# A change to a kernel

A Trainium2 kernel in Tile for eight cores. Each change is traced through the code before it is run; then its result is given, and at the end why.

## The inputs

From the reference program:

~~~python
D_MODEL = 1024
BATCH = 1
SEQ = 256
DEPTH = 2
GRID_W = 64
CTX_LEN = 256
EPS = 1e-6
ROPE_THETA = 10000.0
Q_BLOCK = 128
N_MOD = 6
CHUNK = 128
A_GROUPS = 4
A_WIDTH = 512
A_HEAD = A_WIDTH // A_GROUPS
B_WIDTH = 512
POOL_WINDOWS = (2, 4, 8, 16)
B_GROUP = B_WIDTH // len(POOL_WINDOWS)
AB_IN = 2 * A_WIDTH + B_WIDTH
AB_OUT = A_WIDTH + B_WIDTH
HEAD_DIM = 64
C_HEADS = 8
C_KV_HEADS = 2
C_Q = C_HEADS * HEAD_DIM
C_KV = C_KV_HEADS * HEAD_DIM
D_HEADS = 8
D_NOPE = 64
D_ROPE = 32
D_V = 64
Q_RANK = 384
KV_RANK = 256
OFF_KC = C_Q
OFF_VC = OFF_KC + C_KV
OFF_CQ = OFF_VC + C_KV
OFF_CKV = OFF_CQ + Q_RANK
OFF_KR = OFF_CKV + KV_RANK
CD_IN = OFF_KR + D_ROPE
CD_OUT = C_HEADS * HEAD_DIM + D_HEADS * D_V
D_FF = 2816
N_EXPERTS = 8
TOP_K = 2
D_FF_EXPERT = 2816
kernel_name = "hybrid_diffusion_prefix_trunk"
_drawn_inputs = setup_float32
def setup_float32(seed: int = 0) -> dict:
    key = jax.random.key(0)
    ks = iter(jax.random.split(key, 32))
    n_even = (DEPTH + 1) // 2
    n_odd = DEPTH // 2
    D = D_MODEL
    def nrm(shape, scale):
        return scale * jax.random.normal(next(ks), shape, jnp.float32)
    def gain(shape):
        return 1.0 + 0.1 * jax.random.normal(next(ks), shape, jnp.float32)
    return {
        "x": nrm((BATCH, SEQ, D), 1.0),
        "c": nrm((BATCH, D), 1.0),
        "ctx": nrm((BATCH, CTX_LEN, D), 1.0),
        "c_ctx": nrm((D,), 1.0),
        "ada_w": nrm((DEPTH, D, N_MOD * D), D ** -0.5),
        "ada_b": nrm((DEPTH, N_MOD * D), 0.02),
        "ab_w_in": nrm((n_even, D, AB_IN), D ** -0.5),
        "a_v_gain": gain((n_even, A_WIDTH)),
        "a_w_s": nrm((n_even, A_GROUPS, CHUNK, CHUNK), CHUNK ** -0.5),
        "a_b_s": gain((n_even, A_GROUPS, CHUNK)),
        "b_w_pool": nrm((n_even, len(POOL_WINDOWS), B_GROUP, B_GROUP), B_GROUP ** -0.5),
        "b_scale": gain((n_even, B_WIDTH)),
        "ab_w_out": nrm((n_even, AB_OUT, D), AB_OUT ** -0.5),
        "ffn_w_gate": nrm((n_even, D, D_FF), D ** -0.5),
        "ffn_w_up": nrm((n_even, D, D_FF), D ** -0.5),
        "ffn_w_down": nrm((n_even, D_FF, D), D_FF ** -0.5),
        "cd_w_in": nrm((n_odd, D, CD_IN), D ** -0.5),
        "c_q_gain": gain((n_odd, HEAD_DIM)),
        "c_k_gain": gain((n_odd, HEAD_DIM)),
        "d_cq_gain": gain((n_odd, Q_RANK)),
        "d_ckv_gain": gain((n_odd, KV_RANK)),
        "d_w_uq": nrm((n_odd, Q_RANK, D_HEADS * (D_NOPE + D_ROPE)), Q_RANK ** -0.5),
        "d_w_ukv": nrm((n_odd, KV_RANK, D_HEADS * (D_NOPE + D_V)), KV_RANK ** -0.5),
        "cd_w_out": nrm((n_odd, CD_OUT, D), CD_OUT ** -0.5),
        "moe_router": nrm((n_odd, D, N_EXPERTS), D ** -0.5),
        "moe_w_gate": nrm((n_odd, N_EXPERTS, D, D_FF_EXPERT), D ** -0.5),
        "moe_w_up": nrm((n_odd, N_EXPERTS, D, D_FF_EXPERT), D ** -0.5),
        "moe_w_down": nrm((n_odd, N_EXPERTS, D_FF_EXPERT, D), D_FF_EXPERT ** -0.5),
        "final_gain": gain((D,)),
    }
def setup_float32(seed=0):
    import zlib
    import numpy as np
    out = dict(_drawn_inputs(seed))
    spreads = {}
    factors = {'c_q_gain': 8.0, 'c_k_gain': 7.016, 'd_cq_gain': 3.794}
    for name, (base, spread) in spreads.items():
        noise = np.random.default_rng([zlib.crc32(name.encode()), seed]).standard_normal(out[name].shape)
        drawn = base * np.exp(spread * noise) if base else spread * noise
        out[name] = __import__('jax').numpy.asarray(drawn.astype(out[name].dtype))
    for name, factor in factors.items():
        out[name] = (out[name] * factor).astype(out[name].dtype)
    return out
def setup_inputs():
    return {k: jnp.asarray(v).astype(jnp.bfloat16) for k, v in setup_float32(0).items()}
~~~

## The kernel

This version passes the check below. Parts that the changes do not touch are left out, as marked.

~~~python
import numpy as np
import concourse.bass as bass
# ... lines 3 to 8 stand in the diff
AX = mybir.AxisListType
G = [list(range(8))]
A8 = ("core_a", "core_b", "hbm")
EPS = 1e-6
NE = 8
FS = 352
MT = [(0, 128), (128, 128), (256, 96)]
def input_shard_spec():
    return {
        "ada_w": (None, None, A8),
        "ada_b": (None, A8),
        "a_w_s": (None, None, ("core_b", "hbm"), None),
        "a_b_s": (None, None, ("core_b", "hbm")),
        "ffn_w_gate": (None, None, A8),
        "ffn_w_up": (None, None, A8),
        "ffn_w_down": (None, A8, None),
        "moe_w_gate": (None, None, None, A8),
        "moe_w_up": (None, None, None, A8),
        "moe_w_down": (None, None, A8, None),
    }
def _pool_table():
    t = np.zeros((8, 96, 4, 64), np.float32)
    for r in range(8):
        s = 32 * r - 8
        for g, w in enumerate((2, 4, 8, 16)):
            for i in range(32):
# ... lines 35 to 57 left out
        out[r, :32, 128:160] = np.concatenate([cd[sl], cd[sl]], 1)
        out[r, :32, 160:192] = np.concatenate([-sd[sl], sd[sl]], 1)
        out[r, 32:, 0:64] = 1.0
        out[r, 32:, 128:160] = 1.0
    return out
def kernel(tc, ins, outs):
    nc = tc.nc
    V, S, T, P = nc.vector, nc.scalar, nc.tensor, nc.gpsimd
    c_pool = nc.inline_tensor(_pool_table(), name="c_pool")
    c_rope = nc.inline_tensor(_rope_table(), name="c_rope")
    tri = np.triu(np.ones((128, 128), np.float32), 1)
    c_mat = nc.inline_tensor(np.concatenate([np.eye(128, dtype=np.float32), tri], 1), name="c_mat")
    es = []
    def sbpool(name, **kw):
        p = tc.sbuf_pool(name=name, bufs=1, **kw)
        es.append(p)
        return p.__enter__()
    wp = sbpool("wts")
    pers = sbpool("pers")
    cur = [pers]
    def phase(name):
        if cur[0] is not pers:
            es.pop().__exit__(None, None, None)
        cur[0] = sbpool(name, reuse_waits="tile") if name else pers
    psp = tc.psum_pool(name="ps", bufs=8)
# ... lines 83 to 89 stand in the diff
        p, n = dst.shape[0], int(np.prod(dst.shape[1:]))
        nrs[0] += 1
        x, y, t = (at([p, n], F32, f"rsq{a}{nrs[0]}") for a in "xyt")
        V.tensor_scalar_add(x[:], src, EPS)
        V.tensor_single_scalar(y[:].bitcast(I32), x[:].bitcast(I32), 1, OP.logical_shift_right)
        V.tensor_scalar(y[:].bitcast(I32), y[:].bitcast(I32), -1.0, float(0x5F3759DF), OP.mult, OP.add)
        for i in range(2):
            V.scalar_tensor_tensor(t[:], y[:], -0.5, y[:], OP.mult, OP.mult)
            V.tensor_mul(t[:], t[:], x[:])
            V.scalar_tensor_tensor(dst if i else y[:], t[:], 1.5, y[:], OP.add, OP.mult)
    def wt(shape, off, name):
        return wp.tile(shape, BF, name=name, tag=name, offset=off)
    def at(shape, dt, name, **kw):
        return (pers if name in PERS else cur[0]).tile(shape, dt, name=name, tag=name, **kw)
# ... lines 104 to 109 stand in the diff
    ch = nc.s_assert_within(128 * (pid // 4), 0, 128)
    own = nc.s_assert_within(32 * pid, 0, 224)
    vrow = at([49, 128], BF, "vrow")
    def vload(a, b, src):
        ld(out=vrow[a:b, :], in_=src.rearrange("(k p) -> k p", p=128))
    vload(0, 8, ins["c"][0, :])
    vload(8, 16, ins["c_ctx"][:])
    cm32 = at([128, 256], F32, "cm32")
    ld(out=cm32[:], in_=c_mat[:])
    tx = at([128, 1024], BF, "tx")
    tcx = at([128, 1024], BF, "tcx")
    th = at([96, 1024], BF, "th")
    ld(out=tx[:], in_=xd[0, bass.ds(ch, 128), :])
    ld(out=tcx[:], in_=cd_[0, bass.ds(ch, 128), :])
    for v, src in enumerate((xd, cd_)):
        ld(out=th[48 * v:48 * v + 8, :], in_=src[0, bass.ds(pre, 8), :])
        ld(out=th[48 * v + 8:48 * v + 40, :], in_=src[0, bass.ds(own, 32), :])
        ld(out=th[48 * v + 40:48 * v + 48, :], in_=src[0, bass.ds(post, 8), :])
    GU = 11328
    DN = 6144
    w_ada0 = wt([128, 8, 768], 40960, "w_ada0")
    w_in = [wt([128, 8, 512], 8192 * i, f"w_in{i}") for i in range(3)]
    w_out = wt([128, 8, 1024], 24576, "w_out")
    w_fg = wt([128, 8, FS], 5 * GU, "w_fg")
    w_fu = wt([128, 8, FS], 5 * GU + 5632, "w_fu")
    w_fd = wt([128, 3, 1024], 6 * GU, "w_fd")
    w_ada1 = wt([128, 8, 768], 6 * GU + DN, "w_ada1")
    w_cd = wt([128, 8, 1440], 8 * GU, "w_cd")
    w_co = wt([128, 8, 1024], 8 * GU + 23040, "w_co")
    w_uq = wt([128, 3, 768], 8 * GU + 39424, "w_uq")
    w_ukv = wt([128, 2, 1024], 8 * GU + 44032, "w_ukv")
    def kp(src):
# ... lines 142 to 148 stand in the diff
    vload(32, 36, ins["b_scale"][0, :])
    vload(36, 44, ins["final_gain"][:])
    vload(44, 47, ins["d_cq_gain"][0, :])
    vload(47, 49, ins["d_ckv_gain"][0, :])
# ... lines 153 to 159 stand in the diff
    ld(out=bsb[:], in_=ins["a_b_s"][0:1].flatten().partition_broadcast(128).rearrange("a (g p) -> a g p", g=4))
    wpl = at([128, 4, 128], BF, "wpl")
    ld(out=wpl[:], in_=ins["b_w_pool"][0].rearrange("g i o -> i g o"))
    ptf = at([96, 4, 64], F32, "ptf")
# ... lines 164 to 177 stand in the diff
    for i, nm in enumerate(("c_q_gain", "c_k_gain")):
        g = ins[nm][0:1, :].flatten().partition_broadcast(64)
        ld(out=gqk[:, 2 * i, :], in_=g)
        ld(out=gqk[:, 2 * i + 1, 0:32], in_=g[:, 32:64])
        ld(out=gqk[:, 2 * i + 1, 32:64], in_=g[:, 0:32])
# ... lines 183 to 202 stand in the diff
    V.memset(onesD[:], 1.0 / 1024)
    ones1 = at([128, 128], BF, "ones1")
    V.memset(ones1[:], 1.0)
    vt_ps = bank(BF)
    T.transpose(vt_ps[:, 0:16], vrow[0:16, :], ident[0:16, 0:16])
    ct = at([128, 16], F32, "ct")
    V.tensor_copy(ct[:], vt_ps[:, 0:16])
    cth = at([128, 16], F32, "cth")
    S.activation(cth[:], ct[:], ACT.Tanh, scale=0.5)
    V.tensor_scalar(cth[:], cth[:], 0.5, 0.5, OP.mult, OP.add)
    V.tensor_mul(ct[:], ct[:], cth[:])
    sil = at([128, 8, 4], BF, "sil")
    ctv = ct[:].rearrange("p (v k) -> p k v", v=2)
    V.tensor_copy(sil[:, :, 0:2], ctv)
    silf = at([128, 8, 2], F32, "silf")
    V.tensor_copy(silf[:], sil[:, :, 0:2])
    V.tensor_sub(sil[:, :, 2:4], ctv, silf[:])
    vr_ps = bank(BF)
    T.transpose(vr_ps[:, 0:49], vrow[0:49, :], ident[0:49, 0:49])
    vec = at([128, 49], F32, "vec")
    V.tensor_copy(vec[:], vr_ps[:, 0:49])
    vgain, bscale, fgain = vec[:, 28:32], vec[:, 32:36], vec[:, 36:44]
    cqg, ckvg = vec[:, 44:47], vec[:, 47:49]
    def ada_mods(l, w):
        ps = bank()
        pv = ps[:, 0:24].rearrange("p (i v) -> p i v", v=4)
        for i in range(6):
            for k in range(8):
                T.matmul(pv[:, i, :], w[:, k, 128 * i:128 * i + 128], sil[:, k, :], start=(k == 0), stop=(k == 7), skip_group_check=True)
        m = at([128, 6, 2], F32, f"mine{l}")
        t = at([128, 6, 2], F32, f"mt{l}")
        vb = vec[:, 16 + 6 * l:22 + 6 * l].unsqueeze(2).to_broadcast([128, 6, 2])
        V.tensor_add(t[:], pv[:, :, 2:4], vb)
        V.tensor_add(m[:], pv[:, :, 0:2], t[:])
        every = at([128, 8, 12], F32, f"mods{l}")
        gather(every[:], m[:].rearrange("p i v -> p (i v)"), "R p f -> S p R f")
        M = every[:].rearrange("p r (i v) -> p (r i) v", v=2)
        sc1 = at([128, 8, 2], F32, f"sc1_{l}")
        sc2 = at([128, 8, 2], F32, f"sc2_{l}")
        V.tensor_scalar_add(sc1[:], M[:, 8:16, :], 1.0)
        V.tensor_scalar_add(sc2[:], M[:, 32:40, :], 1.0)
        return dict(sh1=M[:, 0:8, :], sc1=sc1, g1=M[:, 16:24, :], sh2=M[:, 24:32, :], sc2=sc2, g2=M[:, 40:48, :])
    def xchg(out, in_, **kw):
        with tc.collective(replica_groups=G, shared_outs=[out], sems=1) as cc:
            (recv,) = cc.sems
            inc = cc.remote_dma_broadcast_einops(out, in_, remote_sem=recv, **kw)
            cc.wait_inc(recv, inc, acquire=[out])
    def gather(out, in_, pat, **kw):
        xchg(out, in_, repeat=pat, **kw)
    def a2a(out, in_, pat="R p S f -> S p R f"):
# ... lines 253 to 259 stand in the diff
    rst = at([128, 4], F32, "rst")
    rsq(rst[:], ms[:])
    xT = at([128, 8, 64], F32, "xT")
    pst = bank(BF)
    pv = pst[:].rearrange("p (k t) -> p k t", k=8)
# ... lines 265 to 288 stand in the diff
        for v in range(2):
# ... lines 290 to 296 stand in the diff
            T.matmul(ps[:], hC[:, k, v, :], w_in[1][:, k, :], start=(k == 0), stop=(k == 7))
        vf = at([128, 512], F32, f"vf{v}")
        S.activation(vf[:], ps[:], ACT.Gelu)
        S.activation(junk[:, 0:512], vf[:], ACT.Square, scale=512 ** -0.5, accum_out=ms2[:, v:v + 1])
        V.tensor_copy(vg[v][:], vf[:])
    rs2 = at([128, 2], F32, "rs2")
    rsq(rs2[:], ms2[:])
# ... lines 304 to 310 stand in the diff
    for g in range(4):
        for k in range(8):
# ... lines 313 to 319 stand in the diff
    psv = pss[:, 0:256].rearrange("p (g v t) -> p g v t", g=4, v=2)
    for g in range(4):
# ... lines 322 to 328 stand in the diff
    psp_ = bank()
# ... lines 330 to 336 stand in the diff
    for g in range(4):
        T.matmul(pyv[:, g, :], wpl[:, g, :], pool_t[:, g, :], start=True, stop=True, skip_group_check=True)
    V.tensor_mul(cat[:, 4:8, :], pyv, bscale.unsqueeze(2).to_broadcast([128, 4, 64]))
    tmp = at([128, 8, 64], F32, "tmp")
    def vb(a):
        return a.unsqueeze(3).to_broadcast([128, 8, 2, 32])
    def v4(a):
        return a.rearrange("p k (v t) -> p k v t", v=2)
    def resid(ps, g, n=64):
        pv = ps[:, 0:8 * n].rearrange("p (k t) -> p k t", k=8)
        if n == 64:
            V.tensor_mul(v4(tmp[:]), v4(pv), vb(g))
        else:
            V.tensor_mul(tmp[:, :, 0:32], pv, g[:, :, 0:1].to_broadcast([128, 8, 32]))
        V.tensor_add(xT[:, :, 0:n], xT[:, :, 0:n], tmp[:, :, 0:n])
    psm = bank()
    pm = psm[:].rearrange("p (k t) -> p k t", k=8)
    for j in range(8):
# ... lines 355 to 361 stand in the diff
        S.activation(sq[:, :, 0:n], xT[:, :, 0:n], ACT.Square)
        ps = bank()
        for k in range(8):
            T.matmul(ps[:, 0:n], onesD[:], sq[:, k, 0:n], start=(k == 0), stop=(k == 7))
        rsq(rb[:, 0:n], ps[:, 0:n])
        V.tensor_mul(hN[:, :, 0:n], xT[:, :, 0:n], rb[:, 0:n].unsqueeze(1).to_broadcast([128, 8, n]))
    def modul(out, sc, sh, n=64):
        if n == 64:
            V.tensor_mul(v4(hN[:]), v4(hN[:]), vb(sc[:]))
            V.tensor_add(v4(out[:]), v4(hN[:]), vb(sh))
        else:
# ... lines 373 to 386 stand in the diff
        for w, ps in ((w_fg, pg), (w_fu, pu_)):
            for k in range(8):
# ... lines 389 to 395 stand in the diff
            T.matmul(ps[:], w_fd[0:n, m, 128 * j:128 * j + 128], fact[0:n, m, :], start=(m == 0), stop=(m == 2))
        src = ps[:].rearrange("p (s t) -> p s t", s=8)
        if j % 2:
# ... lines 399 to 410 stand in the diff
    for h0, hn, gi in ((0, 8, 0), (8, 2, 2)):
# ... lines 412 to 418 stand in the diff
    for a, b in ((0, 512), (512, 1024), (1024, 1440)):
        ps = bank()
        for k in range(8):
            T.matmul(ps[0:64, 0:b - a], h1[:, k, :], w_cd[:, k, a:b], start=(k == 0), stop=(k == 7))
# ... lines 423 to 445 stand in the diff
    V.tensor_mul(sqr[:, :, 32:64], zqk[:, :, 0:32], tabs[:, 1, :, 32:64])
    V.tensor_mul(zqk, zqk, tabs[:, 0])
    V.tensor_add(pk[:, :, 0:64], zqk[:, 0:8], sqr[:, 0:8])
    V.tensor_add(pk[:, :, 64:128].rearrange("p (a b) d -> p a b d", a=2), zqk[:, 8:10].unsqueeze(2).to_broadcast([64, 2, 4, 64]),
                 sqr[:, 8:10].unsqueeze(2).to_broadcast([64, 2, 4, 64]))
    P.tensor_copy(pk[:, :, 128:192].rearrange("p (a b) d -> p a b d", a=2),
                  zs[:, 640:768].rearrange("p (a d) -> p a d", a=2).unsqueeze(2).to_broadcast([64, 2, 4, 64]))
    krr = at([64, 2, 32], F32, "krr")
    kr = zs[:, 1408:1440]
    V.tensor_mul(krr[:, 0, 0:16], kr[:, 16:32], rtb[:, 160:176])
    V.tensor_mul(krr[:, 0, 16:32], kr[:, 0:16], rtb[:, 176:192])
    V.tensor_mul(krr[:, 1, :], kr, rtb[:, 128:160])
    V.tensor_add(pk[:, :, 352:384], krr[:, 0:1, :].to_broadcast([64, 8, 32]), krr[:, 1:2, :].to_broadcast([64, 8, 32]))
    qd = at([64, 8, 96], F32, "qd")
    qdf = qd[:].rearrange("p h d -> p (h d)")
    for a, b in ((0, 384), (384, 768)):
        ps = bank()
        for k in range(3):
            T.matmul(ps[0:64, 0:384], cnT[:, k, :], w_uq[:, k, a:b], start=(k == 0), stop=(k == 2))
        S.copy(out=qdf[:, a:b], in_=ps[0:64, 0:384])
    P.tensor_copy(pk[:, :, 192:256], qd[:, :, 0:64])
    qr = at([64, 8, 32], F32, "qr")
    def rt(a, b):
        return rtb[:, a:b].unsqueeze(1).to_broadcast([64, 8, b - a])
    V.tensor_mul(qr[:, :, 0:16], qd[:, :, 80:96], rt(160, 176))
    V.tensor_mul(qr[:, :, 16:32], qd[:, :, 64:80], rt(176, 192))
    V.tensor_mul(qd[:, :, 64:96], qd[:, :, 64:96], rt(128, 160))
    V.tensor_add(pk[:, :, 256:288], qd[:, :, 64:96], qr[:])
    for a in range(2):
        ps = bank()
        for k in range(2):
            T.matmul(ps[0:64, :], cnT[:, 3 + k, :], w_ukv[:, k, 512 * a:512 * a + 512], start=(k == 0), stop=(k == 1))
# ... lines 478 to 498 stand in the diff
    for i, d in enumerate((64, 96)):
        sc = d ** -0.5
        for b in range(2):
            c = 2 * i + b
            ps = bank()
# ... lines 504 to 518 stand in the diff
                V.tensor_copy(prT[:], ptv[0:64])
            vo = 128 if i == 0 else 384
# ... lines 521 to 527 stand in the diff
    for j in range(8):
        for r in range(8):
            T.matmul(pm[:, j, :], w_co[:, r, 128 * j:128 * j + 128], ro[:, r, :], start=(r == 0), stop=(r == 7), skip_group_check=True)
    resid(psm, m1["g1"], 32)
    norm(32)
    modul(None, m1["sc2"], m1["sh2"], 32)
    rtf = at([128, 8, 8], F32, "rtf")
    V.tensor_copy(rtf[:], rtr[:])
# ... lines 536 to 547 stand in the diff
    top = at([32, 8], F32, "top")
    V.max(top[:], lg[:])
    nv0 = at([32, 2], F32, "nv0")
    V.tensor_scalar_mul(nv0[:, 0:1], top[:, 0:1], -1.0)
    ex = at([32, 8], F32, "ex")
    S.activation(ex[:], lg[:], ACT.Exp, bias=nv0[:, 0:1])
    S.activation(nv0[:, 1:2], top[:, 1:2], ACT.Exp, bias=nv0[:, 0:1])
# ... lines 555 to 561 stand in the diff
    phase("ph_moe")
    iota1 = at([128, 256], BF, "iota1")
# ... lines 564 to 570 stand in the diff
        bk = [mp.tile([128, 512], F32, name=f"bk{i}", tag=f"bk{i}") for i in range(8)]
        def half(i):
            return bk[i][:].rearrange("p (a n) -> p a n", a=2)
# ... lines 574 to 580 stand in the diff
        V.tensor_copy(mkf[:], mk[:])
        rkp = bk[7][:, 0:24].rearrange("p (a e) -> p a e", a=3)
        T.matmul(rkp[:, 0, :], triu[:], mk[:, 0, :], start=True, stop=True, skip_group_check=True)
        T.matmul(rkp[:, 1, :], ones1[:], mk[:, 0, :], start=True, stop=False, skip_group_check=True)
        T.matmul(rkp[:, 1, :], triu[:], mk[:, 1, :], start=False, stop=True, skip_group_check=True)
        T.matmul(rkp[:, 2, :], ones1[:], mk[:, 0, :], start=True, stop=False, skip_group_check=True)
        T.matmul(rkp[:, 2, :], ones1[:], mk[:, 1, :], start=False, stop=True, skip_group_check=True)
        r1 = at([128, 2, 8], F32, "r1")
        V.scalar_tensor_tensor(r1[:], rkp[:, 0:2, :], 1.0, mkf[:], OP.add, OP.mult)
        cnt = at([128, 8], F32, "cnt")
        V.tensor_copy(cnt[:], rkp[:, 2, :])
        cum = at([128, 9], F32, "cum")
        V.memset(cum[:, 0:1], 0.0)
        one8 = at([128, 8], F32, "one8")
        V.memset(one8[:], 1.0)
        V.tensor_tensor_scan(cum[:, 1:9], one8[:], cnt[:], 0.0, OP.mult, OP.add)
# ... lines 597 to 604 stand in the diff
        for e in range(NE):
            for b in range(2):
                V.tensor_scalar(pe_t[e][:, b, :], iota1[:], r1[:, b, e:e + 1], None, OP.is_equal)
        cp = at([128, 2, 8], F32, "cp")
        V.tensor_add(cp[:], r1[:], cum[:, 0:8].unsqueeze(1).to_broadcast([128, 2, 8]))
        V.tensor_mul(cp[:], cp[:], mkf[:])
        chi = at([128, 2, 4], F32, "chi")
        V.tensor_reduce(chi[:, :, 0:1], cp[:], AX.X, OP.max)
        V.tensor_reduce(chi[:, :, 1:2], cp[:], AX.X, OP.add)
        V.tensor_sub(chi[:, :, 1:2], chi[:, :, 1:2], chi[:, :, 0:1])
        V.tensor_tensor(cp[:], cp[:], chi[:, :, 0:1].to_broadcast([128, 2, 8]), OP.is_equal)
        V.tensor_mul(cp[:], cp[:], gt[:])
# ... lines 617 to 623 stand in the diff
            for e in range(NE):
                if nm == "pe":
                    eng.move_shape([eng.shape_register(e)], [[(1, ns[e])]])
                else:
                    eng.move_shape([eng.shape_register(e)], [[(1, ns[e])]])
                    eng.move_shape([eng.shape_register(8 + e)], [[(1, ns[e]), (256, 2)]])
            regs[nm] = [eng.shape_register(i) for i in range(16)]
        ost = [eng.value_load(ri[0:1, 8 + e:9 + e], min_val=0, max_val=512) for eng in (V, S) for e in range(NE)]
        hg = [at([128, 8, 256], BF, f"hg{i}") for i in range(2)]
        fa = at([128, NE, 3, 256], BF, "fa")
        def do_gather(e):
            for j in range(4):
                pb = half(j)
                for a in range(2):
                    k = 2 * j + a
                    for b in range(2):
                        T.matmul(pb[:, a, :].shape_from_register(regs["pe"][e]), hall[:, b, 128 * k:128 * k + 128],
                                 pe_t[e][:, b, :].shape_from_register(regs["pe"][e]), start=(b == 0), stop=(b == 1), skip_group_check=True)
                dst = hg[e % 2][:, 2 * j:2 * j + 2, :]
                if j % 2:
                    S.activation(dst.shape_from_register(regs["act"][8 + e]), pb.shape_from_register(regs["act"][8 + e]), ACT.Copy)
                else:
                    V.tensor_scalar(dst.shape_from_register(regs["dve"][8 + e]), pb.shape_from_register(regs["dve"][8 + e]), 1.0, None, OP.mult)
        sgm = [at([128, 256], F32, f"sgm{i}") for i in range(2)]
        def do_gu(e):
            for m, (o, n) in enumerate(MT):
                pb = half(4 + m)
                for a in range(2):
                    for k in range(8):
                        T.matmul(pb[:, a, :].shape_from_register(regs["pe"][e]), w_gu[e][:, (8 * a + k) * FS + o:(8 * a + k) * FS + o + 128],
                                 hg[e % 2][:, k, :].shape_from_register(regs["pe"][e]), start=(k == 0), stop=(k == 7), skip_group_check=True)
                s_ = sgm[m % 2]
                S.activation(s_[:], pb[:, 0, :], ACT.Silu)
                V.tensor_mul(fa[:, e, m, :], s_[:], pb[:, 1, :])
        do_gather(0)
        for e in range(NE):
# ... lines 660 to 674 stand in the diff
                q = 2 * ((2 * e + hf) % 3)
                for i in range(4):
                    j = 4 * hf + i
                    o_ = half(q + i // 2)[:, i % 2, :]
                    for m, (o, n) in enumerate(MT):
                        T.matmul(o_.shape_from_register(regs["pe"][e]), w_dn[e][:, m, 128 * j:128 * j + 128],
                                 fa[:, e, m, :].shape_from_register(regs["pe"][e]), start=(m == 0), stop=(m == 2), skip_group_check=True)
                for i in range(2):
                    dst = yc[hf][:, 2 * i:2 * i + 2, bass.ds(ost[8 * hf + e], 256)]
                    if hf:
                        S.copy(out=dst, in_=half(q + i))
                    else:
                        V.tensor_copy(dst, half(q + i))
# ... lines 688 to 703 stand in the diff
                T.matmul(pb, ys[:, s, 128 * j:128 * j + 128], smt[:, s, :], start=(s == 0), stop=(s == 3))
            src = pb.rearrange("p (b s t) -> p s t b", b=2, s=8)
            dst = part2[:, :, j, :].rearrange("p s (t b) -> p s t b", b=2)
            if j % 2:
# ... lines 708 to 718 stand in the diff
            T.matmul(bk[7][:, 0:32], onesD[:], sq[:, k, 0:32], start=(k == 0), stop=(k == 7))
# ... lines 720 to 731 stand in the diff
        p.__exit__(None, None, None)
~~~

## The check

Each version is built for the chip and then run in the instruction-level simulator with its race detector on. The run must end, and the outputs must be finite and agree with the reference within bounds. A version can fail by a data race, a semaphore race, a deadlock, NaN or inf, wrong values, a read of memory that it has not written, or a refusal by the build. The simulator fills memory that was never written with NaN and refuses most reads of bytes that still belong to an earlier tile. Tile gives a tile its slot at its first write; tiles of one tag take their slots in the order in which the code first writes them, while other ready work may be reordered; a deadlock over slots is found when the kernel is built. The race detector takes semaphore waits and drains, with what follows from them, as order. Queue order serves between TensorE's matmuls and transposes, except in the row-tile case below; on another engine it does not order a compute instruction's write after an earlier compute instruction's read, whatever the distance. It also counts as data races, when nothing orders them, two engines on one PSUM bank and 32-partition quadrant, reads included; two matmuls from different row tiles of one tiling mode into one bank and quadrant; and two Pool instructions in which different Q7 cores both read or both write the same 16 partitions, the cores being counted from each operand's start partition. A wait on an engine's compute instruction covers its earlier compute instructions. Most reads of SBUF or PSUM bytes last written under another tensor's name are refused, padding included.

## Change 1, to the kernel above

~~~diff
--- before.py
+++ after.py
@@ -3,6 +3,7 @@
 from concourse import mybir
 BF = mybir.dt.bfloat16
 F32 = mybir.dt.float32
+H = mybir.dt.float16
 I32 = mybir.dt.int32
 ACT = mybir.ActivationFunctionType
 OP = mybir.AluOpType
@@ -83,7 +84,7 @@
     pp = psp.__enter__()
     def bank(dt=F32):
         return pp.tile([128, 512 if dt == F32 else 1024], dt, name="bank", tag="bank")
-    PERS = set("vrow rtb gqk rtr ident triu onesD ones1 ct cth sil silf vec mine0 mine1 mt0 mt1 mods0 mods1 "
+    PERS = set("idh vrow rtb gqk rtr ident triu onesD ones1 ct cth sil silf vec mine0 mine1 mt0 mt1 mods0 mods1 "
                "sc1_0 sc2_0 sc1_1 sc2_1 xT tmp sq hN rb h2 h1 rtf hb hm lg top nv0 ex".split())
     nrs = [0]
     def rsq(dst, src):
@@ -104,6 +105,13 @@
     phase("ph_ab")
     pid = nc.sync.partition_id()
     ld = nc.sync.dma_start
+    bulk = []
+    SYNC = mybir.DependencyInfo(mybir.DependencyClass.Sync, mybir.DependencyReason.DATA)
+    def ldw(out, in_):
+        i = ld(out=out, in_=in_)
+        if len(bulk) >= 2:
+            tc.add_manual_dep(i.ins, bulk[-2].ins.name, SYNC, reason="bulk load depth")
+        bulk.append(i)
     xd, cd_ = ins["x"], ins["ctx"]
     pre = nc.s_assert_within(32 * pid - 8 + 8 * ((7 - pid) // 7), 0, 216)
     post = nc.s_assert_within(32 * pid + 32 - 8 * (pid // 7), 0, 248)
@@ -142,7 +150,7 @@
         return src.rearrange("(k p) n -> p k n", p=128)
     ada = ins["ada_w"]
     for h in range(2):
-        ld(out=w_ada0[:, 4 * h:4 * h + 4, :], in_=kp(ada[0, 512 * h:512 * h + 512, :]))
+        ldw(out=w_ada0[:, 4 * h:4 * h + 4, :], in_=kp(ada[0, 512 * h:512 * h + 512, :]))
     vload(16, 22, ins["ada_b"][0, :])
     vload(22, 28, ins["ada_b"][1, :])
     vload(28, 32, ins["a_v_gain"][0, :])
@@ -153,7 +161,7 @@
     win = ins["ab_w_in"]
     for i in (1, 2, 0):
         for h in range(2):
-            ld(out=w_in[i][:, 4 * h:4 * h + 4, :], in_=kp(win[0, 512 * h:512 * h + 512, 512 * i:512 * i + 512]))
+            ldw(out=w_in[i][:, 4 * h:4 * h + 4, :], in_=kp(win[0, 512 * h:512 * h + 512, 512 * i:512 * i + 512]))
     ws = at([32, 4, 128], BF, "ws")
     ld(out=ws[:], in_=ins["a_w_s"][0].rearrange("g p q -> p g q"))
     bsb = at([128, 4, 32], BF, "bsb")
@@ -164,14 +172,14 @@
     ld(out=ptf[:], in_=c_pool[bass.ds(pid, 1), :, :, :].rearrange("a p g t -> (a p) g t"))
     wo = ins["ab_w_out"]
     for h in range(2):
-        ld(out=w_out[:, 4 * h:4 * h + 4, :], in_=kp(wo[0, 512 * h:512 * h + 512, :]))
-    ld(out=w_fg[:], in_=kp(ins["ffn_w_gate"][0]))
-    ld(out=w_fu[:], in_=kp(ins["ffn_w_up"][0]))
+        ldw(out=w_out[:, 4 * h:4 * h + 4, :], in_=kp(wo[0, 512 * h:512 * h + 512, :]))
+    ldw(out=w_fg[:], in_=kp(ins["ffn_w_gate"][0]))
+    ldw(out=w_fu[:], in_=kp(ins["ffn_w_up"][0]))
     def ld_down(dst, src):
-        ld(out=dst[:, 0:2, :], in_=src[0:256, :].rearrange("(m p) n -> p m n", p=128))
-        ld(out=dst[0:96, 2, :], in_=src[256:352, :])
+        ldw(out=dst[:, 0:2, :], in_=src[0:256, :].rearrange("(m p) n -> p m n", p=128))
+        ldw(out=dst[0:96, 2, :], in_=src[256:352, :])
     ld_down(w_fd, ins["ffn_w_down"][0])
-    ld(out=w_ada1[:], in_=kp(ada[1]))
+    ldw(out=w_ada1[:], in_=kp(ada[1]))
     rtb = at([64, 192], F32, "rtb")
     ld(out=rtb[:], in_=c_rope[bass.ds(pid, 1), :, :].rearrange("a p t -> (a p) t"))
     gqk = at([64, 4, 64], BF, "gqk")
@@ -183,20 +191,22 @@
     rtr = at([128, 8, 8], BF, "rtr")
     ld(out=rtr[:], in_=kp(ins["moe_router"][0]))
     for h in range(2):
-        ld(out=w_cd[:, 4 * h:4 * h + 4, :], in_=kp(ins["cd_w_in"][0, 512 * h:512 * h + 512, :]))
-    ld(out=w_uq[:], in_=kp(ins["d_w_uq"][0]))
-    ld(out=w_ukv[:], in_=kp(ins["d_w_ukv"][0]))
+        ldw(out=w_cd[:, 4 * h:4 * h + 4, :], in_=kp(ins["cd_w_in"][0, 512 * h:512 * h + 512, :]))
+    ldw(out=w_uq[:], in_=kp(ins["d_w_uq"][0]))
+    ldw(out=w_ukv[:], in_=kp(ins["d_w_ukv"][0]))
     co = ins["cd_w_out"][0]
-    ld(out=w_co[0:64, :, :], in_=co[0:512, :].rearrange("(r p) n -> p r n", p=64))
-    ld(out=w_co[64:128, :, :], in_=co[512:1024, :].rearrange("(r p) n -> p r n", p=64))
+    ldw(out=w_co[0:64, :, :], in_=co[0:512, :].rearrange("(r p) n -> p r n", p=64))
+    ldw(out=w_co[64:128, :, :], in_=co[512:1024, :].rearrange("(r p) n -> p r n", p=64))
     w_gu = [wt([128, 16 * FS + 32], e * GU, f"w_gu{e}") for e in range(NE)]
     w_dn = [wt([128, 3, 1024], 8 * GU + e * DN, f"w_dn{e}") for e in range(NE)]
     for e in range(NE):
         P.memset(w_gu[e][:, 16 * FS:], 0.0)
         for a, nm in enumerate(("moe_w_gate", "moe_w_up")):
-            ld(out=w_gu[e][:, 8 * FS * a:8 * FS * a + 8 * FS].rearrange("p (k n) -> p k n", k=8), in_=kp(ins[nm][0, e]))
+            ldw(out=w_gu[e][:, 8 * FS * a:8 * FS * a + 8 * FS].rearrange("p (k n) -> p k n", k=8), in_=kp(ins[nm][0, e]))
     ident = at([128, 128], BF, "ident")
     V.tensor_copy(ident[:], cm32[:, 0:128])
+    idh = at([128, 128], H, "idh")
+    V.tensor_copy(idh[:], cm32[:, 0:128])
     triu = at([128, 128], BF, "triu")
     V.tensor_copy(triu[:], cm32[:, 128:256])
     onesD = at([128, 128], BF, "onesD")
@@ -253,7 +263,7 @@
         xchg(out, in_, rearrange=pat)
     ms = at([128, 4], F32, "ms")
     V.memset(ms[:], 1.0)
-    junk = at([128, 1024], BF, "junk")
+    junk = at([128, 1024], H, "junk")
     tiles = [(tx, 128), (tcx, 128), (th, 96)]
     for i, (t, n) in enumerate(tiles):
         S.activation(junk[0:n, :], t[0:n, :], ACT.Square, scale=1.0 / 32, accum_out=ms[0:n, i:i + 1])
@@ -265,24 +275,25 @@
     for k in range(8):
         T.transpose(pv[:, k, 0:96], th[:, 128 * k:128 * k + 128], ident[0:96, 0:96])
     V.tensor_copy(xT[:].rearrange("p k (v t) -> p k v t", v=2), pv[:, :, 0:96].rearrange("p k (v t) -> p k v t", v=2)[:, :, :, 8:40])
-    hC = at([128, 8, 2, 128], BF, "hC")
-    hH = at([128, 8, 2, 48], BF, "hH")
+    hC = at([128, 8, 2, 128], H, "hC")
+    hH = at([128, 8, 2, 48], H, "hH")
     for i, (t, n) in enumerate(tiles):
-        V.tensor_scalar_mul(t[0:n, :], t[0:n, :], rst[0:n, i:i + 1])
-        pst = bank(BF)
+        tn = at([128, 1024], H, f"tn{i}")
+        V.tensor_scalar_mul(tn[0:n, :], t[0:n, :], rst[0:n, i:i + 1])
+        pst = bank(H)
         pv = pst[:].rearrange("p (k t) -> p k t", k=8)
         for k in range(8):
-            T.transpose(pv[:, k, 0:n], t[0:n, 128 * k:128 * k + 128], ident[0:n, 0:n])
+            T.transpose(pv[:, k, 0:n], tn[0:n, 128 * k:128 * k + 128], idh[0:n, 0:n])
         if i < 2:
             S.copy(out=hC[:, :, i, :], in_=pv[:, :, 0:n])
         else:
             V.tensor_copy(hH[:], pv[:, :, 0:n].rearrange("p k (v t) -> p k v t", v=2))
-    wst = at([128, 4, 32], BF, "wst")
+    wst = at([128, 4, 32], H, "wst")
     pw = bank(BF)
     for g in range(4):
         T.transpose(pw[:, 32 * g:32 * g + 32], ws[:, g, :], ident[0:32, 0:32])
     V.tensor_copy(wst[:], pw[:, 0:128].rearrange("p (g t) -> p g t", g=4))
-    pt = at([96, 4, 64], BF, "pt")
+    pt = at([96, 4, 64], H, "pt")
     V.tensor_copy(pt[:], ptf[:])
     m0 = ada_mods(0, w_ada0)
     for k in range(8):
@@ -290,7 +301,7 @@
             for h_ in (hC, hH):
                 V.tensor_scalar(h_[:, k, v, :], h_[:, k, v, :], m0["sc1"][:, k, v:v + 1], m0["sh1"][:, k, v:v + 1], OP.mult, OP.add)
     ms2 = at([128, 2], F32, "ms2")
-    vg = [at([128, 512], BF, f"vg{v}") for v in range(2)]
+    vg = [at([128, 512], H, f"vg{v}") for v in range(2)]
     for v in range(2):
         ps = bank()
         for k in range(8):
@@ -304,7 +315,7 @@
     psz = bank()
     for k in range(8):
         T.matmul(psz[0:96, :], hH[:, k].rearrange("p v t -> p (v t)"), w_in[2][:, k, :], start=(k == 0), stop=(k == 7))
-    zb = at([96, 512], BF, "zb")
+    zb = at([96, 512], H, "zb")
     V.tensor_copy(zb[:], psz[0:96, :])
     psu = bank()
     pu = psu[:, 0:256].rearrange("p (g t) -> p g t", g=4)
@@ -313,7 +324,7 @@
             T.matmul(pu[:, g, :], w_in[0][:, k, 128 * g:128 * g + 128], hH[:, k, :, 8:40], start=(k == 0), stop=(k == 7), skip_group_check=True)
     ug = at([128, 4, 64], F32, "ug")
     S.activation(ug[:], pu, ACT.Gelu)
-    wsv = at([128, 2, 4, 32], BF, "wsv")
+    wsv = at([128, 2, 4, 32], H, "wsv")
     for v in range(2):
         V.tensor_scalar_mul(wsv[:, v], wst[:], rs2[:, v:v + 1])
     pss = bank()
@@ -322,7 +333,7 @@
         for v in range(2):
             T.matmul(psv[:, g, v, :], vg[v][:, 128 * g:128 * g + 128], wsv[:, v, g, :], start=True, stop=True, skip_group_check=True)
     sb = at([128, 4, 2, 32], F32, "sb")
-    cat = at([128, 8, 64], BF, "cat")
+    cat = at([128, 8, 64], H, "cat")
     for g in range(4):
         V.scalar_tensor_tensor(sb[:, g], psv[:, g], vgain[:, g:g + 1], bsb[:, g, :].unsqueeze(1).to_broadcast([128, 2, 32]), OP.mult, OP.add)
     V.tensor_mul(cat[:, 0:4, :], sb[:].rearrange("p g v t -> p g (v t)"), ug[:])
@@ -330,7 +341,7 @@
     ppv = psp_[:, 0:256].rearrange("p (g t) -> p g t", g=4)
     for g in range(4):
         T.matmul(ppv[:, g, :], zb[:, 128 * g:128 * g + 128], pt[:, g, :], start=True, stop=True, skip_group_check=True)
-    pool_t = at([128, 4, 64], BF, "pool_t")
+    pool_t = at([128, 4, 64], H, "pool_t")
     V.tensor_copy(pool_t[:], ppv)
     psy = bank()
     pyv = psy[:, 0:256].rearrange("p (g t) -> p g t", g=4)
@@ -355,7 +366,7 @@
         for k in range(8):
             T.matmul(pm[:, j, :], w_out[:, k, 128 * j:128 * j + 128], cat[:, k, :], start=(k == 0), stop=(k == 7), skip_group_check=True)
     resid(psm, m0["g1"])
-    sq = at([128, 8, 64], BF, "sq")
+    sq = at([128, 8, 64], H, "sq")
     hN = at([128, 8, 64], F32, "hN")
     rb = at([128, 64], F32, "rb")
     def norm(n=64):
@@ -373,14 +384,14 @@
             b = [128, 8, 32]
             V.tensor_mul(hN[:, :, 0:n], hN[:, :, 0:n], sc[:, :, 0:1].to_broadcast(b))
             V.tensor_add(hN[:, :, 0:n], hN[:, :, 0:n], sh[:, :, 0:1].to_broadcast(b))
-    h2 = at([128, 8, 64], BF, "h2")
+    h2 = at([128, 8, 64], H, "h2")
     norm()
     modul(h2, m0["sc2"], m0["sh2"])
     phase("ph_ffn")
-    H2 = at([128, 8, 512], BF, "H2")
+    H2 = at([128, 8, 512], H, "H2")
     gather(H2[:], h2[:].rearrange("p k t -> p (k t)"), "R p f -> S p R f")
     H2v = H2[:].rearrange("p r (k t) -> p r k t", k=8)
-    fact = at([128, 3, 512], BF, "fact")
+    fact = at([128, 3, 512], H, "fact")
     sg = at([128, 512], F32, "sg")
     for m, (o, n) in enumerate(MT):
         pg, pu_ = bank(), bank()
@@ -389,7 +400,7 @@
                 T.matmul(ps[0:n, :], w[:, k, o:o + n], H2v[:, :, k, :], start=(k == 0), stop=(k == 7))
         S.activation(sg[0:n, :], pg[0:n, :], ACT.Silu)
         V.tensor_mul(fact[0:n, m, :], sg[0:n, :], pu_[0:n, :])
-    part = at([128, 8, 8, 64], BF, "part")
+    part = at([128, 8, 8, 64], H, "part")
     for j in range(8):
         ps = bank()
         for m, (o, n) in enumerate(MT):
@@ -399,12 +410,12 @@
             S.copy(out=part[:, :, j, :], in_=src)
         else:
             V.tensor_copy(part[:, :, j, :], src)
-    fr = at([128, 8, 512], BF, "fr")
+    fr = at([128, 8, 512], H, "fr")
     a2a(fr[:], part[:].rearrange("p s j t -> p s (j t)"))
     m1 = ada_mods(1, w_ada1)
     psf = bank()
     for r in range(8):
-        T.matmul(psf[:], ident[:], fr[:, r, :], start=(r == 0), stop=(r == 7))
+        T.matmul(psf[:], idh[:], fr[:, r, :], start=(r == 0), stop=(r == 7))
     resid(psf, m0["g2"])
     phase("ph_l1")
     tabs = at([64, 2, 10, 64], F32, "tabs")
@@ -412,7 +423,7 @@
         for z in range(2):
             V.tensor_mul(tabs[:, z, h0:h0 + hn, :], rtb[:, 64 * z:64 * z + 64].unsqueeze(1).to_broadcast([64, hn, 64]),
                          gqk[:, gi + z, :].unsqueeze(1).to_broadcast([64, hn, 64]))
-    h1 = at([128, 8, 64], BF, "h1")
+    h1 = at([128, 8, 64], H, "h1")
     norm()
     modul(h1, m1["sc1"], m1["sh1"])
     zs = at([64, 1440], F32, "zs")
@@ -423,23 +434,23 @@
         S.copy(out=zs[:, a:b], in_=ps[0:64, 0:b - a])
     st1 = at([64, 12], F32, "st1")
     sqz = at([64, 10, 64], F32, "sqz")
-    junk = at([64, 384], BF, "junk1")
+    junk = at([64, 384], H, "junk1")
     zqk = zs[:, 0:640].rearrange("p (h d) -> p h d", d=64)
     S.activation(sqz[:], zqk, ACT.Square, scale=0.125)
     V.tensor_reduce(st1[:, 0:10], sqz[:], AX.X, OP.add)
     S.activation(junk[0:64, 0:384], zs[:, 768:1152], ACT.Square, scale=384 ** -0.5, accum_out=st1[:, 10:11])
     S.activation(junk[0:64, 0:256], zs[:, 1152:1408], ACT.Square, scale=1.0 / 16, accum_out=st1[:, 11:12])
     rsq(st1[:], st1[:])
-    cn = at([64, 640], BF, "cn")
+    cn = at([64, 640], H, "cn")
     V.tensor_scalar_mul(cn[:, 0:384], zs[:, 768:1152], st1[:, 10:11])
     V.tensor_scalar_mul(cn[:, 384:640], zs[:, 1152:1408], st1[:, 11:12])
-    pst = bank(BF)
+    pst = bank(H)
     pv = pst[:].rearrange("p (k t) -> p k t", k=16)
     for k in range(5):
-        T.transpose(pv[:, k, :], cn[:, 128 * k:128 * k + 128], ident[0:64, 0:64])
-    cnT = at([128, 5, 64], BF, "cnT")
+        T.transpose(pv[:, k, :], cn[:, 128 * k:128 * k + 128], idh[0:64, 0:64])
+    cnT = at([128, 5, 64], H, "cnT")
     V.tensor_mul(cnT[:], pv[:, 0:5, :], vec[:, 44:49].unsqueeze(2).to_broadcast([128, 5, 64]))
-    pk = at([64, 8, 448], BF, "pk")
+    pk = at([64, 8, 448], H, "pk")
     sqr = sqz
     V.tensor_mul(zqk, zqk, st1[:, 0:10].unsqueeze(2).to_broadcast([64, 10, 64]))
     V.tensor_mul(sqr[:, :, 0:32], zqk[:, :, 32:64], tabs[:, 1, :, 0:32])
@@ -478,21 +489,21 @@
         kv = ps[0:64, :].rearrange("p (h d) -> p h d", h=4)
         V.tensor_copy(pk[:, 4 * a:4 * a + 4, 288:352], kv[:, :, 0:64])
         S.copy(out=pk[:, 4 * a:4 * a + 4, 384:448], in_=kv[:, :, 64:128])
-    rk = at([64, 8, 448], BF, "rk")
+    rk = at([64, 8, 448], H, "rk")
     a2a(rk[:], pk[:])
     qT, kT = [], []
     for i, (qo, ko, d) in enumerate(((0, 64, 64), (192, 288, 96))):
-        pq, pk_ = bank(BF), bank(BF)
+        pq, pk_ = bank(H), bank(H)
         for r in range(8):
-            T.transpose(pq[0:d, 32 * r:32 * r + 32], rk[0:32, r, qo:qo + d], ident[0:32, 0:32])
-            T.transpose(pk_[0:d, 64 * r:64 * r + 64], rk[:, r, ko:ko + d], ident[0:64, 0:64])
-        q_ = at([d, 256], BF, f"qT{i}")
-        k_ = at([d, 512], BF, f"kT{i}")
+            T.transpose(pq[0:d, 32 * r:32 * r + 32], rk[0:32, r, qo:qo + d], idh[0:32, 0:32])
+            T.transpose(pk_[0:d, 64 * r:64 * r + 64], rk[:, r, ko:ko + d], idh[0:64, 0:64])
+        q_ = at([d, 256], H, f"qT{i}")
+        k_ = at([d, 512], H, f"kT{i}")
         V.tensor_copy(q_[:], pq[0:d, 0:256])
         S.copy(out=k_[:], in_=pk_[0:d, 0:512])
         qT.append(q_)
         kT.append(k_)
-    oT = at([128, 8, 32], BF, "oT")
+    oT = at([128, 8, 32], H, "oT")
     pso = bank()
     mx = at([128, 4], F32, "mx")
     sm = at([128, 4], F32, "sm")
@@ -504,15 +515,15 @@
             T.matmul(ps[:], qT[i][:, 128 * b:128 * b + 128], kT[i][:], start=True, stop=True)
             V.tensor_reduce(mx[:, c:c + 1], ps[:], AX.X, OP.max)
             V.tensor_scalar_mul(mx[:, c:c + 1], mx[:, c:c + 1], -sc)
-            pr = at([128, 512], BF, f"pr{c}")
+            pr = at([128, 512], H, f"pr{c}")
             S.activation(pr[:], ps[:], ACT.Exp, bias=mx[:, c:c + 1], scale=sc, accum_out=sm[:, c:c + 1])
             V.reciprocal(sm[:, c:c + 1], sm[:, c:c + 1])
             V.tensor_scalar_mul(pr[:], pr[:], sm[:, c:c + 1])
-            pt_ = bank(BF)
+            pt_ = bank(H)
             ptv = pt_[:].rearrange("p (r q) -> p r q", r=8)
             for r in range(8):
-                T.transpose(ptv[0:64, r, :], pr[:, 64 * r:64 * r + 64], ident[:])
-            prT = at([64, 8, 128], BF, f"prT{c}")
+                T.transpose(ptv[0:64, r, :], pr[:, 64 * r:64 * r + 64], idh[:])
+            prT = at([64, 8, 128], H, f"prT{c}")
             if b:
                 S.copy(out=prT[:], in_=ptv[0:64])
             else:
@@ -521,7 +532,7 @@
             for r in range(8):
                 T.matmul(pso[64 * i:64 * i + 64, 128 * b:128 * b + 128], rk[:, r, vo:vo + 64], prT[:, r, :], start=(r == 0), stop=(r == 7), skip_group_check=True)
         V.tensor_copy(oT[64 * i:64 * i + 64].rearrange("p r t -> p (r t)"), pso[64 * i:64 * i + 64, 0:256])
-    ro = at([128, 8, 32], BF, "ro")
+    ro = at([128, 8, 32], H, "ro")
     a2a(ro[:], oT[:])
     psm = bank()
     pm = psm[:, 0:256].rearrange("p (k t) -> p k t", k=8)
@@ -536,12 +547,12 @@
     psl = bank()
     for k in range(8):
         T.matmul(psl[0:32, 0:8], hN[:, k, 0:32], rtf[:, k, :], start=(k == 0), stop=(k == 7))
-    hb = at([128, 8, 32], BF, "hb")
+    hb = at([128, 8, 32], H, "hb")
     S.copy(out=hb[:], in_=hN[:, :, 0:32])
-    pst = bank(BF)
+    pst = bank(H)
     for k in range(8):
-        T.transpose(pst[0:32, 128 * k:128 * k + 128], hb[:, k, :], ident[:])
-    hm = at([32, 1040], BF, "hm")
+        T.transpose(pst[0:32, 128 * k:128 * k + 128], hb[:, k, :], idh[:])
+    hm = at([32, 1032], H, "hm")
     S.copy(out=hm[:, 0:1024], in_=pst[0:32, :])
     lg = at([32, 8], F32, "lg")
     V.tensor_copy(lg[:], psl[0:32, 0:8])
@@ -555,7 +566,7 @@
     V.tensor_scalar_add(nv0[:, 1:2], nv0[:, 1:2], 1.0)
     V.reciprocal(nv0[:, 1:2], nv0[:, 1:2])
     V.scalar_tensor_tensor(lg[:], lg[:], top[:, 1:2], ex[:], OP.is_ge, OP.mult)
-    V.tensor_scalar_mul(hm[:, 1024:1040].bitcast(F32), lg[:], nv0[:, 1:2])
+    V.tensor_scalar_mul(hm[:, 1024:1032], lg[:], nv0[:, 1:2])
     for e in range(NE):
         P.memset(w_dn[e][96:128, 2, :], 0.0)
         ld_down(w_dn[e], ins["moe_w_down"][0, e])
@@ -564,7 +575,7 @@
     P.iota(iota1[:], [[1, 256]], base=1, channel_multiplier=0, allow_small_or_imprecise_dtypes=True)
     iotaf = at([128, 512], F32, "iotaf")
     P.iota(iotaf[:], [[1, 512]], base=1, channel_multiplier=0, allow_small_or_imprecise_dtypes=True)
-    hall = at([128, 2, 1040], BF, "hall")
+    hall = at([128, 2, 1032], H, "hall")
     gather(hall[:], hm[:], "R (p b) f -> S (R p) b f", sizes={"b": 2})
     psp.__exit__(None, None, None)
     with tc.psum_pool(name="mps", bufs=1) as mp:
@@ -574,7 +585,7 @@
         for i in range(8):
             V.memset(bk[i][:], 0.0)
         gt = at([128, 2, 8], F32, "gt")
-        V.tensor_copy(gt[:], hall[:, :, 1024:1040].bitcast(F32))
+        V.tensor_copy(gt[:], hall[:, :, 1024:1032])
         mk = at([128, 2, 8], BF, "mk")
         V.tensor_scalar(mk[:], gt[:], 0.0, None, OP.is_gt)
         mkf = at([128, 2, 8], F32, "mkf")
@@ -597,8 +608,8 @@
         ri = at([1, 16], I32, "ri")
         V.tensor_scalar_max(ri[:, 0:8], cnt[0:1, :], 1.0)
         V.tensor_copy(ri[:, 8:16], cum[0:1, 0:8])
-        smt = at([128, 4, 256], BF, "smt")
-        yc = [at([128, 4, 768], BF, f"yc{i}") for i in range(2)]
+        smt = at([128, 4, 256], H, "smt")
+        yc = [at([128, 4, 768], H, f"yc{i}") for i in range(2)]
         sub = tc.sbuf_pool(name="sub1", bufs=1, reuse_waits="tile")
         cur[0] = sub.__enter__()
         pe_t = [at([128, 2, 256], BF, f"pe{e}") for e in range(NE)]
@@ -617,7 +628,7 @@
         V.tensor_reduce(chi[:, :, 2:3], cp[:], AX.X, OP.add)
         V.tensor_reduce(chi[:, :, 3:4], gt[:], AX.X, OP.add)
         V.tensor_sub(chi[:, :, 3:4], chi[:, :, 3:4], chi[:, :, 2:3])
-        scm = at([128, 2, 512], BF, "scm")
+        scm = at([128, 2, 512], H, "scm")
         regs = {}
         for nm, eng in (("pe", T), ("act", S), ("dve", V)):
             ns = [eng.value_load(ri[0:1, e:e + 1], min_val=1, max_val=256) for e in range(NE)]
@@ -660,15 +671,15 @@
             if e + 1 < NE:
                 do_gather(e + 1)
             do_gu(e)
-        scl = sgm[0][:].bitcast(BF)
+        scl = sgm[0][:].bitcast(H)
         for b in range(2):
             V.tensor_scalar(scm[:, b, :], iotaf[:], chi[:, b, 0:1], chi[:, b, 2:3], OP.is_equal, OP.mult)
             V.tensor_scalar(scl, iotaf[:], chi[:, b, 1:2], chi[:, b, 3:4], OP.is_equal, OP.mult)
             V.tensor_add(scm[:, b, :], scm[:, b, :], scl)
-        b7 = bk[7][:].bitcast(BF).rearrange("p (s t) -> p s t", s=4)
+        b7 = bk[7][:].bitcast(H).rearrange("p (s t) -> p s t", s=4)
         for s in range(4):
             for b in range(2):
-                T.transpose(b7[:, s, 128 * b:128 * b + 128], scm[:, b, 128 * s:128 * s + 128], ident[:])
+                T.transpose(b7[:, s, 128 * b:128 * b + 128], scm[:, b, 128 * s:128 * s + 128], idh[:])
         S.copy(out=smt[:], in_=b7)
         for e in range(NE):
             for hf in range(2):
@@ -688,16 +699,16 @@
         sub.__exit__(None, None, None)
         sub = tc.sbuf_pool(name="sub2", bufs=1, reuse_waits="tile")
         cur[0] = sub.__enter__()
-        ys = at([128, 4, 1024], BF, "ys")
+        ys = at([128, 4, 1024], H, "ys")
         for s in range(4):
-            pb = bk[s % 2][:].bitcast(BF)
+            pb = bk[s % 2][:].bitcast(H)
             for j in range(8):
-                T.transpose(pb[:, 128 * j:128 * j + 128], yc[j // 4][:, j % 4, 128 * s:128 * s + 128], ident[:])
+                T.transpose(pb[:, 128 * j:128 * j + 128], yc[j // 4][:, j % 4, 128 * s:128 * s + 128], idh[:])
             if s % 2:
                 S.copy(out=ys[:, s, :], in_=pb)
             else:
                 V.tensor_copy(ys[:, s, :], pb)
-        part2 = at([128, 8, 8, 32], BF, "part2")
+        part2 = at([128, 8, 8, 32], H, "part2")
         for j in range(8):
             pb = bk[2 + j % 4][:, 0:256]
             for s in range(4):
@@ -708,11 +719,11 @@
                 S.copy(out=dst, in_=src)
             else:
                 V.tensor_copy(dst, src)
-        yr = at([128, 8, 256], BF, "yr")
+        yr = at([128, 8, 256], H, "yr")
         a2a(yr[:], part2[:].rearrange("p s j t -> p s (j t)"))
         psf = bk[6]
         for r in range(8):
-            T.matmul(psf[:, 0:256], ident[:], yr[:, r, :], start=(r == 0), stop=(r == 7))
+            T.matmul(psf[:, 0:256], idh[:], yr[:, r, :], start=(r == 0), stop=(r == 7))
         resid(psf, m1["g2"], 32)
         S.activation(sq[:, :, 0:32], xT[:, :, 0:32], ACT.Square)
         for k in range(8):
@@ -720,12 +731,13 @@
         rsq(rb[:, 0:32], bk[7][:, 0:32])
         V.tensor_mul(hN[:, :, 0:32], xT[:, :, 0:32], rb[:, 0:32].unsqueeze(1).to_broadcast([128, 8, 32]))
         V.tensor_mul(hb[:], hN[:, :, 0:32], fgain.unsqueeze(2).to_broadcast([128, 8, 32]))
-        pb = bk[0][:].bitcast(BF)
+        pb = bk[0][:].bitcast(H)
         for k in range(8):
-            T.transpose(pb[0:32, 128 * k:128 * k + 128], hb[:, k, :], ident[:])
-        S.copy(out=hm[:, 0:1024], in_=pb[0:32, :])
-        oall = at([32, 8, 1024], BF, "oall")
-        gather(oall[:], hm[:, 0:1024], "R p f -> S p R f")
+            T.transpose(pb[0:32, 128 * k:128 * k + 128], hb[:, k, :], idh[:])
+        hmo = at([32, 1024], BF, "hmo")
+        S.copy(out=hmo[:], in_=pb[0:32, :])
+        oall = wt([32, 8, 1024], 0, "oall")
+        gather(oall[:], hmo[:], "R p f -> S p R f")
         ld(out=outs[0][0].rearrange("(r p) f -> p r f", r=8), in_=oall[:])
         sub.__exit__(None, None, None)
     for p in reversed(es):
~~~

### Trace

1. Hunks in diff order.
- New alias `H` = float16. `idh` joins `PERS`.
- `ldw` wraps `ld`. It gives each bulk load a Sync edge to the load two places earlier. All weight loads move to it.
- `idh` [128,128] H is written from `cm32`.
- Layer 0: `junk`, `hC`, `hH`, `wst`, `pt`, `vg`, `zb`, `wsv`, `cat`, `pool_t`, `sq`, `h2` become H. New `tn0..2` replace in-place scaling of `tx`, `tcx`, `th`.
- FFN: `H2`, `fact`, `part`, `fr` become H. The summing matmul uses `idh`.
- Layer 1: `h1`, `junk1`, `cn`, `cnT`, `pk`, `rk`, `qT`, `kT`, `pr`, `prT`, `oT`, `ro`, `hb` become H, with `bank(H)` for transposes.
- `hm` shrinks to [32,1032] H and `hall` to [128,2,1032] H. Gates are plain fp16 in columns 1024:1032.
- MoE: `smt`, `yc`, `scm`, `scl`, `ys`, `part2`, `yr` become H, with PSUM bitcasts to H.
- Output: new `hmo` [32,1024] BF. `oall` moves to `wt(..., 0)` in the weight pool.

2. `ldw`, first trips. Load 0 (`w_ada0`, h=0) and load 1 (h=1) get no edge, because `len(bulk)` is 0 and 1. Load 2 (`w_in[1]`, h=0) sees length 2, so `bulk[-2]` is load 0. The append follows the edge, so the index is right. The last load, `w_dn[7]` rows 0:96, waits for `w_dn[6]`'s row-tail load. Does the call mean "i waits for bulk[-2]"? `issue_after` adds an edge to the earlier instruction from each later one, so "from" is the dependent. `add_manual_dep(i.ins, bulk[-2].ins.name, ...)` has that form. The edge points backwards.

3. Can the chain close a cycle with slot waits? Bulk order is ada0, in1, in2, in0, out, fg, fu, fd, ada1, cd, uq, ukv, co, gu0..7, dn0..7.
- `w_gu0` at bytes 0..11328 waits for readers of `w_in[0]` and `w_in[1]`. These readers need only loads earlier in the chain.
- `w_gu3` and `w_gu4` (33984..56640) lie over `w_out` and `w_ada0`.
- `w_gu5` at 56640..67968 waits for `w_fg` and `w_fu`. The FFN needs `w_fg`, `w_fu` and `w_fd`, all before `w_gu0`.
- `w_gu6` and `w_gu7` wait for `w_fd` and `w_ada1`, whose readers come at layer 1's start.
- `w_dn0..7` from 90624 wait for `w_cd`, `w_co`, `w_uq` and `w_ukv`, read by attention, which needs no `w_gu`.

Every edge and slot wait leads to an earlier load or to compute fed by one. No cycle appears.

4. Transposes must write their input's dtype.
- `th` raw is BF into `bank(BF)` with `ident`. `tn` is H into `bank(H)` with `idh`. `ws` is BF into `pw` BF.
- `cn`, `rk`, `pr` and `hb` are H into `bank(H)` with `idh`.
- `scm` goes into `bk[7]` bitcast H, `yc` into `bk[0]` and `bk[1]` bitcast H, and final `hb` into `bk[0]` bitcast H.

`bank(H)` takes the 1024 branch: 2048 bytes, one bank. The writes listed here are even-length, unit-step runs on word boundaries (96 for `tn2`, 32 for q, 64 for k), so each pair is one aligned word. No mismatch.

5. Mixed matmuls: `hC` H against `w_in` BF, `onesD` BF against `sq` H, `hall` H against `pe_t` BF, `w_out` BF against `cat` H. The Trainium skill does not say that both operands must share a 16-bit dtype. The stationary operand is loaded by its own LDWEIGHTS instruction, and both types are 2 bytes. A builder check that refuses the mixture would be unseen; this stays as risk.

6. New tiles and first reads. `idh` is written by `V.tensor_copy(idh[:], cm32...)` before its first transpose and persists through later phases. `tn{i}` rows 0:n are written by the scaling, and the transposes read 0:n. With `th` no longer scaled in place, the raw transposes into `xT` lose only a write-after-read hazard. `hmo` is fully written from `pb[0:32,:]`, 1024 columns, before the gather.

7. Gates. `V.tensor_scalar_mul(hm[:, 1024:1032], ...)` fills 8 fp16 columns and `S.copy` fills 0:1024, so all 1032 columns are written. `hall` receives the same 1032. `mk = gt > 0`: could a small second gate round to zero? Below about 3e-8 it would, and that expert would be dropped with weight zero. Then `chi[...,1]` = sum − max = 0, while `iotaf` starts at 1, so nothing matches. The selection itself compared fp32 `lg`. Harmless.

8. fp16 range, limit 65504. The largest risk is `sq`. Residual values after the FFN are of the order of tens: down-projection rms near 2, times a gate up to about 4, times a few sigma. Squares come to a few thousand at most. `fact` reaches hundreds at worst. q and k carry gains of about 8 and 7 on normalised values. `pr` is at most 1. No overflow is found, and the extra mantissa bits help accuracy.

9. `oall` in the weight pool spans bytes 0..16384 on 32 partitions, over `w_gu0` (0..11328) and part of `w_gu1`. Remote cores write it. Could a peer write while this core still reads `w_gu0`? `shared_outs=[out]` puts the tile in the collective, and Tile's release of `w_gu0` depends on all its accessors; a peer cannot send before the ready signal that follows this core's slot acquisition. All 8×1024 elements per partition arrive, and `ld(out=outs...)` reads them after `acquire=[out]` under the name `oall`. Dtypes are BF to BF to output, so HWDGE needs no cast.

10. Space, `ph_moe` with `sub1`, padded to 32 bytes.
- Weights 8·11328 + 8·6144 = 139776.
- Persistent tiles sum to 17152 with `idh` at 256; `hm` 2064 pads to 2080.
- Phase tiles: 512 + 2048 + 4128 + 416 + 2048 + 12288 = 21440.
- `sub1`: 8192 + 64 + 32 + 2048 + 8192 + 12288 + 2048 = 32864.

The total is 211232 against about 212,800, so about 1,600 bytes remain. `ph_l1`: 139776 + 17152 + about 52672 = 209600, fits. `ph_ab` grows by 6144 to about 38 KB of roughly 56 KB. `sub2` loses 16384 and gains 2048.

11. `scl = sgm[0][:].bitcast(H)` is [128,512], matching `iotaf` [128,512] and a row of `scm`. Vector writes it and later reads it within one tensor, so Tile tracks it. `yc` H columns past the last expert are unaffected by the dtype. PSUM banks keep their old accesses.

12. Weighing. No certain fault was found. The riskiest new access is the remote write of `oall` over `w_gu0`; `shared_outs=[out]` with tile release closes it. The remaining doubts are a refusal of bf16/fp16 mixing in one matmul, the meaning of the manual edge, and tight space. The forecast is that the version passes.

Verdict before the run: it passes the check (chance of passing: 80 in 100).

### Result

The version passed the check.

## Why change 1 passed

A near version produced NaN or inf:

~~~text
concourse.bass_interp.WorkerFailure: Worker process crashed during simulation: 2 (exit code 1), 3 (exit code 1), 4 (exit code 1), 8 (exit code 1)
Worker 2 raised bass_rust.NonfiniteError: hm_1306 has 1 nan elements, 0.0030048076923076925%
(The other workers' errors are in this exception's `raised`, and on stderr.)
~~~

From that version to this one:

~~~diff
--- before.py
+++ after.py
@@ -553,5 +553,5 @@
     for k in range(8):
         T.transpose(pst[0:32, 128 * k:128 * k + 128], hb[:, k, :], idh[:])
-    hm = at([32, 1040], H, "hm")
+    hm = at([32, 1032], H, "hm")
     S.copy(out=hm[:, 0:1024], in_=pst[0:32, :])
     lg = at([32, 8], F32, "lg")
@@ -567,5 +567,5 @@
     V.reciprocal(nv0[:, 1:2], nv0[:, 1:2])
     V.scalar_tensor_tensor(lg[:], lg[:], top[:, 1:2], ex[:], OP.is_ge, OP.mult)
-    V.tensor_scalar_mul(hm[:, 1024:1040].bitcast(F32), lg[:], nv0[:, 1:2])
+    V.tensor_scalar_mul(hm[:, 1024:1032], lg[:], nv0[:, 1:2])
     for e in range(NE):
         P.memset(w_dn[e][96:128, 2, :], 0.0)
@@ -576,5 +576,5 @@
     iotaf = at([128, 512], F32, "iotaf")
     P.iota(iotaf[:], [[1, 512]], base=1, channel_multiplier=0, allow_small_or_imprecise_dtypes=True)
-    hall = at([128, 2, 1040], H, "hall")
+    hall = at([128, 2, 1032], H, "hall")
     gather(hall[:], hm[:], "R (p b) f -> S (R p) b f", sizes={"b": 2})
     psp.__exit__(None, None, None)
@@ -586,5 +586,5 @@
             V.memset(bk[i][:], 0.0)
         gt = at([128, 2, 8], F32, "gt")
-        V.tensor_copy(gt[:], hall[:, :, 1024:1040].bitcast(F32))
+        V.tensor_copy(gt[:], hall[:, :, 1024:1032])
         mk = at([128, 2, 8], BF, "mk")
         V.tensor_scalar(mk[:], gt[:], 0.0, None, OP.is_gt)
~~~

The easiest place to break was the gate columns of `hm`. In the kernel before the change, eight fp32 gates sat in sixteen bf16 columns through `.bitcast(F32)`. The near version kept that packing in an H tile: `hm = at([32, 1040], H, "hm")` with `hm[:, 1024:1040].bitcast(F32)`.

The message fits the rule: the simulator judges most operands element by element in the dtype of the view through which they are read, and the gather reads `hm[:]` without a bitcast, so as H. One NaN in 32 × 1040 = 33280 elements is 0.0030048%, the printed figure. The element is the low half of one fp32 gate: columns 0:1024 are written alike in both versions and are finite in the passing run, and the gates are finite too. An fp16 is NaN when its 5 exponent bits are all ones and its mantissa is nonzero, and low mantissa bits can form that. The high half of a gate from 0 to 1 cannot. The flagged access is likely the gather's read of `hm`; the message names no instruction.

This version writes `V.tensor_scalar_mul(hm[:, 1024:1032], lg[:], nv0[:, 1:2])`. Each gate becomes one finite fp16, and `V.tensor_copy(gt[:], hall[:, :, 1024:1032])` reads it as such. The earlier bf16 packing passed likely because bf16 needs 8 exponent bits all ones, which is rarer; that rests on these inputs.

On a chip the near version would likely be sound, since the gather moves bytes without a cast and Vector reads them back as F32. Not run.

The trace in hindsight. The forecast was right. Step 7 came closest: it showed that all 1032 columns are written as fp16 and that a gate rounded to zero is harmless. It did not ask what fp32 bits in a 16-bit tile would do, which is the danger that the near version exposes.

Two statements are false, neither bearing on the verdict. Step 1 says that all weight loads move to `ldw`, but the loads of `ws`, `wpl` and `rtr` stay on `ld`. Step 3 puts the readers of `w_fd` and `w_ada1` at layer 1's start, but both are read in `ph_ffn`: `w_fd` by the down-projection and `w_ada1` by `ada_mods(1, w_ada1)`. Both readers still need only loads before `w_gu0`, so no cycle arises. Recounted: 17152, 21440, 32864 and the total 211232 against about 212,800 hold.

The pass settles step 5's doubt about mixing bf16 with fp16, the fit in step 10 and, in the build and simulator, the bulk-load edges of steps 2 and 3. Step 8's magnitudes were estimates, and step 2's edge direction was inferred by analogy.

To carry over. When a tile carrying bitcast fp32 payload changes from bf16 to fp16, check whether either 16-bit half can be NaN or inf in the new dtype wherever the tile is read without a bitcast, because the simulator tests most operands in the dtype of the view through which they are read.
